# A change to a kernel

A Trainium2 kernel in Tile for eight cores. Each change is traced through the code before it is run; then its result is given, and at the end why.

## The inputs

From the reference program:

~~~python
D_MODEL = 1024
BATCH = 1
SEQ = 1024
DEPTH = 1
PLE_DIM = 256
NSA_HEADS = 8
NSA_GROUPS = 2
NSA_HPG = NSA_HEADS // NSA_GROUPS
HEAD_DIM = 64
CMP_LEN = 32
CMP_STRIDE = 16
CMP_HIDDEN = 256
SEL_LEN = 64
SEL_TOP = 16
WINDOW = 512
Q_BLOCK = 128
FORCE_SCORE = 1e4
CONV_CH = 512
CONV_WIDTH = 31
D_FF = 2816
FFN_CONV_WIDTH = 3
EPS = 1e-6
NEG = -1e30
NSA_Q = NSA_HEADS * HEAD_DIM
NSA_KV = 3 * 2 * NSA_GROUPS * HEAD_DIM
NSA_GATE = 3 * NSA_HEADS
CONV_IN = 2 * CONV_CH
MERGE = 2 * D_MODEL
N_IN = NSA_Q + NSA_KV + NSA_GATE + CONV_IN + MERGE
IN_SPLITS = (NSA_Q, NSA_Q + NSA_KV, NSA_Q + NSA_KV + NSA_GATE, NSA_Q + NSA_KV + NSA_GATE + CONV_IN)
kernel_name = "hybrid_nsa_conformer_convffn_ple"
~~~

## The kernel

This version passes the check below. Parts that the changes do not touch are left out, as marked.

~~~python
from concourse import mybir
import concourse.bass as bass
import contextlib
BF = mybir.dt.bfloat16
F32 = mybir.dt.float32
ALU = mybir.AluOpType
AF = mybir.ActivationFunctionType
AX = mybir.AxisListType
NEG = -1e30
EPS = 1e-6
G = [list(range(8))]
ALL = ("core_a", "core_b", "hbm")
KB = 1024
OFF = {
    "wzm": 0, "u2a": 0, "fa": 0, "wpg": 16 * KB, "won": 32 * KB, "wco": 40 * KB, "wout": 48 * KB, "wup": 64 * KB,
    "wpl": 75 * KB, "wdn": 79 * KB,
    "uT": 79 * KB, "w1k": 95 * KB, "w1v": 103 * KB, "wA": 111 * KB, "rawk": 120 * KB + 512, "rawv": 122 * KB + 512, "th": 124 * KB + 512,
    "xt": 127 * KB, "pts": 127 * KB, "ptw": 143 * KB, "xs0": 143 * KB, "xs1": 145 * KB, "junk": 147 * KB, "ptc": 153 * KB,
    "qa0": 155 * KB, "qa1": 157 * KB, "qa2": 159 * KB, "ka_s": 161 * KB, "ka_w": 163 * KB,
    "h1": 127 * KB, "h2": 131 * KB, "ct00": 135 * KB, "ct01": 137 * KB, "ct10": 139 * KB, "ct11": 141 * KB,
    "ge0": 143 * KB, "ge1": 145 * KB, "hs0": 147 * KB, "hs1": 149 * KB, "vb0": 151 * KB, "vb1": 153 * KB + 64,
    "hr0": 155 * KB + 128, "hr1": 157 * KB + 128, "hr2": 159 * KB + 128, "gth": 161 * KB + 128, "fin": 163 * KB + 128,
# ... lines 23 to 25 left out
}
def input_shard_spec():
    return {
        "p": (None, None, ALL, None),
        "conv_w": (None, None, ALL),
        "conv_b": (None, ALL),
    }
def kernel(tc, ins, outs):
    nc = tc.nc
    V, S, P, T = nc.vector, nc.scalar, nc.gpsimd, nc.tensor
    pid = nc.partition_id()
    grp = pid // 4
    st = contextlib.ExitStack()
    with st:
        cst = st.enter_context(tc.sbuf_pool(name="cst", bufs=1))
        mm = st.enter_context(tc.sbuf_pool(name="mm", bufs=1))
        def at(name, shape, dtype=BF):
            return mm.tile(shape, dtype, name=name, offset=OFF[name])
        def load(out, in_):
            nc.sync.dma_start(out=out, in_=in_)
        def rows(ap):
            return ap[(slice(None),) * len(ap.shape)].flatten().rearrange("(k p) -> k p", p=128)
        def wview(key):
            return ins[key][0].rearrange("(k p) n -> p k n", p=128)
        def exchange(out, in_, **kw):
            with tc.collective(replica_groups=G, shared_outs=[out], sems=1) as cc:
                (recv,) = cc.sems
                inc = cc.remote_dma_broadcast_einops(out, in_, remote_sem=recv, **kw)
                cc.wait_inc(recv, inc, acquire=[out])
        w_in = wview("w_in")
        gm = cst.tile([8, 128], BF, name="gm")
        load(gm[:], rows(ins["g_mix"]))
        xt = at("xt", [128, 8, 1024])
        for t in range(8):
            load(xt[:, t, :], ins["x"][0, t * 128:(t + 1) * 128, :])
        wA = at("wA", [128, 8, 600])
        def kvcol(j):
            return bass.ds(grp * 64 + (512 + j * 128), 64)
        for (o, c, n) in ((0, bass.ds(pid * 64, 64), 64), (64, kvcol(0), 64), (128, kvcol(2), 64), (192, kvcol(1), 64),
                          (256, kvcol(4), 64), (320, bass.ds(pid * 64 + 1304, 64), 64), (384, bass.ds(pid * 64 + 1816, 64), 64),
                          (448, kvcol(3), 64), (512, kvcol(5), 64), (576, slice(1280, 1304), 24)):
            load(wA[:, :, o:o + n], w_in[:, :, c])
        w1, w2 = {}, {}
        for kv in "kv":
# ... lines 70 to 73 left out
            w2[kv] = cst.tile([128, 2, 64], BF, name="w2" + kv)
            load(w2[kv][:], ins[f"w_cmp_{kv}2"][0].rearrange("(m p) n -> p m n", p=128))
        ident = cst.tile([128, 128], BF, name="ident")
        P.memset(ident[:], 0.0)
        P.affine_select(out=ident[:], in_=ident[:], pattern=[[-1, 128]], compare_op=ALU.not_equal, fill=1.0, base=0, channel_multiplier=1)
        mhalf = cst.tile([128, 1], F32, name="mhalf")
        P.memset(mhalf[:], -0.5)
        stg = cst.tile([72, 128], BF, name="stg")
        cw = cst.tile([32, 128], BF, name="cw")
        w4 = cst.tile([4, 2, 352], BF, name="w4")
        pl_ = nc.gpsimd.dma_start
        pl_(out=stg[40:56, :], in_=rows(ins["cmp_pos_k"]))
        pl_(out=stg[56:72, :], in_=rows(ins["cmp_pos_v"]))
        pl_(out=cw[0:31, :].rearrange("p (a b) -> p a b", a=2), in_=ins["conv_w"][0].unsqueeze(1).to_broadcast([31, 2, 64]))
        pl_(out=cw[31:32, :].rearrange("p (a b) -> p a b", a=2), in_=ins["conv_b"][:, :].unsqueeze(1).to_broadcast([1, 2, 64]))
        pl_(out=stg[24:28, :], in_=rows(ins["conv_ln_g"]))
        pl_(out=stg[28:32, :], in_=rows(ins["conv_ln_b"]))
        pl_(out=stg[32:40, :], in_=rows(ins["b_conv_out"]))
        pl_(out=stg[8:16, :], in_=rows(ins["g_ffn"]))
        pl_(out=stg[16:24, :], in_=rows(ins["g_ple"]))
        for gv in range(2):
            sl = bass.ds(pid * 352 + gv * 2816, 352)
            pl_(out=w4[0:3, gv, :], in_=ins["ffn_conv_w"][0, :, sl])
            pl_(out=w4[3:4, gv, :], in_=ins["ffn_conv_b"][:, sl])
        pl_(out=stg[0:8, :], in_=rows(ins["g_mix"]))
        wzm = at("wzm", [128, 8, 2048])
        for k in range(8):
            load(wzm[:, k, :], w_in[:, k, 2328:4376])
        def wtile(key, name, k0, n=1024):
            t = at(name, [128, k0, n])
            for k in range(0, k0, 2):
                load(t[:, k:k + 2, :], wview(key)[:, k:k + 2, :])
            return t
        wco = wtile("w_conv_out", "wco", 4)
        won = wtile("w_o_nsa", "won", 4)
        wout = wtile("w_out", "wout", 8)
        xo = cst.tile([128, 1024], BF, name="xo")
        load(xo[:], ins["x"][0, bass.ds(pid * 128, 128), :])
        pown = cst.tile([128, 256], BF, name="pown")
        load(pown[:], ins["p"][0, 0])
        wpl = wtile("w_ple", "wpl", 2)
        wup = at("wup", [128, 8, 704])
        for gv in range(2):
            for k in (0, 4):
                load(wup[:, k:k + 4, gv * 352:gv * 352 + 352], wview("w_up")[:, k:k + 4, bass.ds(pid * 352 + gv * 2816, 352)])
        mcaus = cst.tile([128, 128], BF, name="mcaus")
        P.memset(mcaus[:], 0.0)
        P.affine_select(out=mcaus[:], in_=mcaus[:], pattern=[[-1, 128]], compare_op=ALU.is_ge, fill=NEG, base=0, channel_multiplier=1)
        mwin = cst.tile([128, 128], BF, name="mwin")
        P.memset(mwin[:], 0.0)
        P.affine_select(out=mwin[:], in_=mwin[:], pattern=[[1, 128]], compare_op=ALU.is_gt, fill=NEG, base=0, channel_multiplier=-1)
        mcmp = cst.tile([128, 8, 63], BF, name="mcmp")
        P.memset(mcmp[:], 0.0)
        P.affine_select(out=mcmp[:], in_=mcmp[:], pattern=[[128, 8], [-16, 63]], compare_op=ALU.is_ge, fill=NEG, base=-31, channel_multiplier=1)
        nident = cst.tile([128, 128], BF, name="nident")
        P.tensor_scalar(out=nident[:], in0=ident[:], scalar1=-1.0, scalar2=None, op0=ALU.mult)
        def rstd_of(dst, src, mul, eps=EPS):
            tmp = cst.tile([128, 1], F32, name="rs_tmp", bufs=4)
            V.tensor_scalar(out=tmp[:], in0=src, scalar1=mul, scalar2=eps, op0=ALU.mult, op1=ALU.add)
            P.tensor_tensor(out=dst, in0=tmp[:], in1=mhalf[:], op=ALU.pow)
        psa = contextlib.ExitStack()
        pa = psa.enter_context(tc.psum_pool(name="pa", bufs=1))
        def bk(name, tag, dt=F32):
            return pa.tile([128, 512 if dt == F32 else 1024], dt, name=name, tag=tag, bufs={"m": 3, "s": 3, "e": 2}[tag])
        gmp = bk("gmp", "e", BF)
        T.transpose(gmp[:, 0:8], gm[:], ident[0:8, 0:8])
        gmT = cst.tile([128, 8], F32, name="gmT")
        V.tensor_copy(gmT[:], gmp[:, 0:8])
        uT = at("uT", [128, 8, 1024])
        ssq = cst.tile([128, 8], F32, name="ssq")
        rstd = cst.tile([128, 8], F32, name="rstd")
        junk = at("junk", [128, 1024])
        xs_ = [at("xs0", [128, 1024]), at("xs1", [128, 1024])]
        for t in range(8):
            S.activation(out=junk[:], in_=xt[:, t, :], func=AF.Square, accum_out=ssq[:, t:t + 1])
            rstd_of(rstd[:, t:t + 1], ssq[:, t:t + 1], 1.0 / 1024)
            xs = xs_[t % 2]
            V.tensor_scalar(out=xs[:], in0=xt[:, t, :], scalar1=rstd[:, t:t + 1], scalar2=None, op0=ALU.mult)
            tp = bk("tp", "s", BF)
            for k in range(8):
                T.transpose(tp[:, k * 128:(k + 1) * 128], xs[:, k * 128:(k + 1) * 128], ident[:])
            V.tensor_copy(uT[:, :, t * 128:(t + 1) * 128], tp[:].rearrange("p (k t) -> p k t", k=8))
        qa = [at(f"qa{b}", [65, 1024]) for b in range(3)]
        ka_s = at("ka_s", [65, 1024])
        ka_w = at("ka_w", [65, 1024])
        ka_c = cst.tile([65, 64], BF, name="ka_c")
        raw = {kv: at("raw" + kv, [128, 1024]) for kv in "kv"}
        th = at("th", [128, 1024])
        cP = cst.tile([128, 528], BF, name="cP")
        va = {b: cst.tile([128, 8, 65], BF, name="va" + b) for b in "sw"}
        vc = cst.tile([63, 65], BF, name="vc")
        P.memset(ka_s[64:65, :], 1.0)
        P.memset(ka_w[64:65, :], 1.0)
        P.memset(ka_c[64:65, :], 1.0)
        P.memset(cP[:, 0:16], 0.0)
        for b in "sw":
            P.memset(va[b][:, :, 64:65], 1.0)
        P.memset(vc[:, 64:65], 1.0)
        scaled = set()
        def scale_w(o, n):
            for k in range(8):
                V.tensor_scalar(out=wA[:, k, o:o + n], in0=wA[:, k, o:o + n], scalar1=gmT[:, k:k + 1], scalar2=None, op0=ALU.mult)
        def proj(col, n, h, p0=0):
            dst = bk("pj", "m")
            for k in range(8):
                T.matmul(dst[p0:p0 + n, :], lhsT=wA[:, k, col:col + n], rhs=uT[:, k, h * 512:(h + 1) * 512], start=(k == 0), stop=(k == 7))
            return dst
        scale_w(0, 256)
        for h in range(2):
            c = slice(h * 512, h * 512 + 512)
            t1 = proj(0, 128, h)
            S.mul(qa[0][0:64, c], t1[0:64, :], 0.125)
            V.tensor_copy(raw["k"][0:64, c], t1[64:128, :])
            if h == 0:
                S.copy(raw["k"][64:128, 0:511], t1[64:128, 1:512])
            else:
                S.copy(raw["k"][64:128, 511:1023], t1[64:128, :])
            t2 = proj(128, 128, h)
            V.tensor_copy(ka_s[0:64, c], t2[0:64, :])
            V.tensor_copy(raw["v"][0:64, c], t2[64:128, :])
            if h == 0:
                S.copy(raw["v"][64:128, 0:511], t2[64:128, 1:512])
            else:
                S.copy(raw["v"][64:128, 511:1023], t2[64:128, :])
        for b in (1, 2):
            P.tensor_copy(qa[b][0:64, :], qa[0][0:64, :])
        scale_w(256, 344)
        t3 = []
        for h in range(2):
            t4 = proj(384, 64, h, p0=64)
            S.activation(out=th[64:128, h * 512:h * 512 + 512], in_=t4[64:128, :], func=AF.Tanh, scale=0.5)
            t3 = proj(256, 128, h)
            V.tensor_copy(ka_w[0:64, h * 512:h * 512 + 512], t3[0:64, :])
            for par in range(2):
                V.scalar_tensor_tensor(out=cP[par * 64:par * 64 + 64, 16 + h * 256:272 + h * 256], in0=th[64:128, h * 512 + par:h * 512 + 512:2],
                                       scalar=1.0, in1=t3[64:128, par::2], op0=ALU.add, op1=ALU.mult)
        ka = {"s": ka_s, "w": ka_w}
        QI = {"c": 0, "s": 1, "w": 2}
        mx = {b: cst.tile([128, 8, 2], F32, name="mx" + b) for b in "csw"}
        for b in "csw":
            P.memset(mx[b][:], NEG)
        pt = {"s": at("pts", [128, 8, 1024]), "w": at("ptw", [128, 8, 640])}
        ptc = at("ptc", [63, 1024])
        def rowmax(b, i):
            sl = slice(i * 128, i * 128 + 128)
            if b == "c":
                sc = bk("sc", "s")
                T.matmul(sc[:, 0:63], lhsT=qa[0][0:64, sl], rhs=ka_c[0:64, 0:63], start=True, stop=False)
                T.matmul(sc[:, 0:63], lhsT=ident[:], rhs=mcmp[:, i, :], start=False, stop=True)
                V.reduce_max(out=mx["c"][:, i, 0:1], in_=sc[:, 0:63], axis=AX.X)
                return
            j0 = max(0, i - 4) if b == "w" else 0
            n = (i + 1 - j0) * 128
            for ci, c0 in enumerate(range(0, n, 512)):
                c1 = min(n, c0 + 512)
                masks = []
                if c1 == n:
                    masks.append((n - 128 - c0, mcaus))
                if b == "w" and i >= 4 and c0 == 0:
                    masks.append((0, mwin))
                sp = bk("sp", "s")
                T.matmul(sp[:, 0:c1 - c0], lhsT=qa[0][0:64, sl], rhs=ka[b][0:64, j0 * 128 + c0:j0 * 128 + c1], start=True, stop=not masks)
                for mi, (o, mk) in enumerate(masks):
                    T.matmul(sp[:, o:o + 128], lhsT=ident[:], rhs=mk[:], start=False, stop=mi == len(masks) - 1)
                V.reduce_max(out=mx[b][:, i, ci:ci + 1], in_=sp[:, 0:c1 - c0], axis=AX.X)
        def maxrow(b, h):
            mb_ = cst.tile([128, 4], BF, name="mb_", bufs=3)
            V.scalar_tensor_tensor(out=mb_[:], in0=mx[b][:, h * 4:h * 4 + 4, 0], scalar=-1e20, in1=mx[b][:, h * 4:h * 4 + 4, 1], op0=ALU.max, op1=ALU.max)
            mp = bk("mp", "e")
            for i in range(4):
                T.matmul(mp[64:65, i * 128:i * 128 + 128], lhsT=mb_[:, i:i + 1], rhs=nident[:], start=True, stop=True)
            S.copy(qa[QI[b]][64:65, h * 512:h * 512 + 512], mp[64:65, :])
        def expT(b, h):
            q = qa[QI[b]]
            if b == "c":
                cp = bk("cp", "e")
                T.matmul(cp[0:63, :], lhsT=ka_c[:, 0:63], rhs=q[:, h * 512:h * 512 + 512], start=True, stop=False)
                for i in range(4):
                    T.matmul(cp[0:63, i * 128:i * 128 + 128], lhsT=mcmp[:, h * 4 + i, :], rhs=ident[:], start=False, stop=i == 3)
                S.activation(out=ptc[:, h * 512:h * 512 + 512], in_=cp[0:63, :], func=AF.Exp)
                return
            for j in range(4 * h + 4):
                q0 = max(j * 128, h * 512)
                q1 = h * 512 + 512
                if b == "w":
                    q1 = min(q1, j * 128 + 640)
                n = q1 - q0
                if n <= 0:
                    continue
                masks = []
                if q0 == j * 128:
                    masks.append((0, mcaus))
                if b == "w" and q1 == j * 128 + 640:
                    masks.append((n - 128, mwin))
                ep = bk("ep", "e")
                T.matmul(ep[:, 0:n], lhsT=ka[b][:, j * 128:j * 128 + 128], rhs=q[:, q0:q1], start=True, stop=not masks)
                for mi, (o, mk) in enumerate(masks):
                    T.matmul(ep[:, o:o + 128], lhsT=mk[:], rhs=ident[:], start=False, stop=mi == len(masks) - 1)
                S.activation(out=pt[b][:, j, q0 - j * 128:q1 - j * 128], in_=ep[:, 0:n], func=AF.Exp)
        osend = cst.tile([128, 8, 64], BF, name="osend")
        gts = cst.tile([128, 8, 3], F32, name="gts")
        def pvsum(i):
            pv = bk("pv", "m")
            o3 = pv[:, 0:195].rearrange("p (b c) -> p b c", b=3)
            T.matmul(o3[:, 0, :], lhsT=ptc[:, i * 128:i * 128 + 128], rhs=vc[:], start=True, stop=True)
            for bi, b, j0 in ((1, "s", 0), (2, "w", max(0, i - 4))):
                for j in range(j0, i + 1):
                    o = (i - j) * 128
                    T.matmul(o3[:, bi, :], lhsT=pt[b][:, j, o:o + 128], rhs=va[b][:, j, :], start=(j == j0), stop=(j == i))
            fac = cst.tile([128, 3], F32, name="fac", bufs=2)
            V.tensor_scalar(out=fac[:], in0=o3[:, :, 64], scalar1=1e-30, scalar2=None, op0=ALU.max)
            V.reciprocal(fac[:], fac[:])
            V.tensor_mul(fac[:], fac[:], gts[:, i, :])
            ot = cst.tile([128, 64], F32, name="ot", bufs=2)
            V.tensor_scalar(out=ot[:], in0=o3[:, 0, 0:64], scalar1=fac[:, 0:1], scalar2=None, op0=ALU.mult)
            V.scalar_tensor_tensor(out=ot[:], in0=o3[:, 1, 0:64], scalar=fac[:, 1:2], in1=ot[:], op0=ALU.mult, op1=ALU.add)
            V.scalar_tensor_tensor(out=osend[:, i, :], in0=o3[:, 2, 0:64], scalar=fac[:, 2:3], in1=ot[:], op0=ALU.mult, op1=ALU.add)
# ... lines 291 to 309 left out
        FT = ((0, 128), (128, 128), (256, 96))
        for gv in range(2):
# ... lines 312 to 314 left out
        vec = cst.tile([128, 72], F32, name="vec")
        V.tensor_copy(vec[:], vecp[:, 0:72])
        cwT = cst.tile([128, 32], F32, name="cwT")
        V.tensor_copy(cwT[:], vecp[:, 128:160])
        fcw = cst.tile([128, 24], F32, name="fcw")
        for gv in range(2):
# ... lines 321 to 323 left out
        posb16 = cst.tile([128, 32], BF, name="posb16")
        V.tensor_copy(posb16[:], vecp[:, 40:72])
        lnh = cst.tile([128, 8], F32, name="lnh")
        V.tensor_scalar(out=lnh[:], in0=vec[:, 24:32], scalar1=0.5, scalar2=None, op0=ALU.mult)
        gt = cst.tile([128, 8, 3], F32, name="gt")
        for t0, n in ((0, 3), (3, 3), (6, 2)):
            vp = bk("vp", "m")
            v3 = vp[:, 0:n * 152].rearrange("p (t c) -> p t c", c=152)
            for i in range(n):
                t = t0 + i
                for k in range(8):
                    T.matmul(v3[:, i, :], lhsT=uT[:, k, t * 128:(t + 1) * 128], rhs=wA[:, k, 448:600], start=(k == 0), stop=(k == 7))
            V.tensor_copy(va["s"][:, t0:t0 + n, 0:64], v3[:, :, 0:64])
            S.copy(va["w"][:, t0:t0 + n, 0:64], v3[:, :, 64:128])
            v4 = v3[:, :, 128:152].rearrange("p t (j h) -> p t j h", h=8)
            S.activation(out=gt[:, t0:t0 + n, :].unsqueeze(3), in_=v4[:, :, :, bass.ds(pid, 1)], func=AF.Tanh, scale=0.5)
        V.tensor_scalar(out=gts[:], in0=gt[:], scalar1=0.5, scalar2=0.5, op0=ALU.mult, op1=ALU.add)
        for ki, kv in enumerate("kv"):
# ... lines 342 to 349 left out
            pb = cst.tile([128, 2], F32, name="pb", bufs=2)
            V.tensor_copy(pb[:], hp[:, 63:128:64])
            xh = cst.tile([128, 2, 63], F32, name="xh", bufs=2)
            for half in range(2):
                S.activation(out=xh[:, half, :], in_=hp[:, half * 64:half * 64 + 63], func=AF.Identity, bias=pb[:, half:half + 1])
            x2 = cst.tile([128, 2, 63], F32, name="x2", bufs=2)
# ... lines 356 to 360 left out
            hid = cst.tile([128, 2, 64], BF, name="hidc", bufs=2)
# ... lines 362 to 377 left out
        uo = cst.tile([128, 8, 128], BF, name="uo")
        V.tensor_tensor(out=uo[:], in0=uT[:, :, bass.ds(pid * 128, 128)], in1=gmT[:].unsqueeze(2).to_broadcast([128, 8, 128]), op=ALU.mult)
        wexp = cst.tile([128, 16, 2], F32, name="wexp")
        P.memset(wexp[:], 0.0)
        for (p0, d0, d1, j, c0) in ((0, 0, 16, 0, 0), (0, 1, 16, 1, 1), (64, 0, 15, 0, 1), (64, 0, 16, 1, 0)):
            P.tensor_scalar(out=wexp[p0:p0 + 64, d0:d1, j], in0=cwT[p0:p0 + 64, c0:c0 + 2 * (d1 - d0) - 1:2], scalar1=0.5, scalar2=None, op0=ALU.mult)
        i2 = cst.tile([128, 64], F32, name="i2")
        P.tensor_add(i2[:], ident[:, 0:64], ident[:, 64:128])
        wd = cst.tile([128, 16, 2, 64], BF, name="wd")
        P.tensor_tensor(out=wd[:].rearrange("p a b c -> p (a b) c"),
                        in0=wexp[:].rearrange("p a b -> p (a b)").unsqueeze(2).to_broadcast([128, 32, 64]),
                        in1=i2[:].unsqueeze(1).to_broadcast([128, 32, 64]), op=ALU.mult)
        cvp = bk("cvp", "m")
        for d in range(16):
            T.matmul(cvp[:], lhsT=wd[:, d].rearrange("p a b -> p (a b)"), rhs=cP[:, 1 + d:513 + d], start=(d == 0), stop=(d == 15))
        cT = cst.tile([64, 1024], BF, name="cT")
        for par in range(2):
            S.activation(out=cT[:, par::2], in_=cvp[par * 64:par * 64 + 64, :], func=AF.Identity, bias=cwT[par * 64:par * 64 + 64, 31:32])
        crec = cst.tile([64, 8, 128], BF, name="crec")
# ... lines 397 to 399 left out
        orec = cst.tile([128, 8, 64], BF, name="orec")
        exchange(orec[:], osend[:], rearrange="R p S f -> S p R f")
        tg = cst.tile([128, 16, 128], BF, name="tg")
        for q4 in (2, 3, 0, 1):
            zp = bk("zp", "m")
            for m in range(4):
                for k in range(8):
                    c = q4 * 512 + m * 128
                    T.matmul(zp[:, m * 128:m * 128 + 128], lhsT=wzm[:, k, c:c + 128], rhs=uo[:, k, :], start=(k == 0), stop=(k == 7))
            S.activation(out=tg[:, q4 * 4:q4 * 4 + 4, :].rearrange("p a b -> p (a b)"), in_=zp[:], func=AF.Tanh, scale=0.5)
        ctp = bk("ctp", "m", BF)
        for r in range(8):
            T.transpose(ctp[:, r * 64:r * 64 + 64], crec[:, r, :], ident[0:64, 0:64])
        cs = cst.tile([128, 512], BF, name="cs")
        V.tensor_copy(cs[:], ctp[:, 0:512])
        stats = cst.tile([128, V.BN_STATS_DIM], F32, name="stats")
        V.bn_stats(out=stats[:], in_=cs[:])
        mv = cst.tile([128, V.BN_AGGR_DIM], F32, name="mv")
        V.bn_aggr(out=mv[:], in_=stats[:])
        lr = cst.tile([128, 1], F32, name="lr")
        rstd_of(lr[:], mv[:, 1:2], 1.0)
        cn = cst.tile([128, 512], BF, name="cn")
        V.tensor_scalar(out=cn[:], in0=cs[:], scalar1=mv[:, 0:1], scalar2=lr[:], op0=ALU.subtract, op1=ALU.mult)
        cnp = bk("cnp", "m", BF)
        for k in range(4):
            T.transpose(cnp[:, k * 128:k * 128 + 128], cn[:, k * 128:k * 128 + 128], ident[:])
        yh = cst.tile([128, 4, 128], F32, name="yh")
        for k in range(4):
            V.tensor_scalar(out=yh[:, k, :], in0=cnp[:, k * 128:k * 128 + 128], scalar1=lnh[:, k:k + 1], scalar2=lnh[:, 4 + k:5 + k], op0=ALU.mult, op1=ALU.add)
        thc = cst.tile([128, 4, 128], BF, name="thc")
        S.activation(out=thc[:], in_=yh[:], func=AF.Tanh)
        ca = cst.tile([128, 4, 128], BF, name="ca")
        V.scalar_tensor_tensor(out=ca[:], in0=thc[:], scalar=1.0, in1=yh[:], op0=ALU.add, op1=ALU.mult)
        mb = cst.tile([128, 8, 128], BF, name="mb")
        for hf in range(2):
            yp = bk("yp", "m")
# ... lines 436 to 440 left out
            yb = cst.tile([128, 4, 128], BF, name="yb", bufs=2)
# ... lines 442 to 445 left out
        psa.close()
        pb_ = st.enter_context(tc.psum_pool(name="pb", bufs=1, reuse_waits="tile"))
        def b1(name, dt=F32):
            return pb_.tile([128, 512 if dt == F32 else 1024], dt, name=name, tag="b1", bufs=2)
        def acc(name):
            return [pb_.tile([128, 512], F32, name=name + str(i), tag=f"acc{i}") for i in range(2)]
# ... lines 452 to 458 left out
        pT = cst.tile([128, 2, 128], BF, name="pT")
# ... lines 460 to 467 left out
        of = orec[:].rearrange("p r f -> p (r f)")
# ... lines 469 to 473 left out
        for hf in range(2):
# ... lines 475 to 482 left out
        sq1 = cst.tile([128, 2], F32, name="sq1")
# ... lines 484 to 490 left out
        def rs_of(sq, name, f=1.0):
            s1 = cst.tile([128, 1], F32, name=name + "s")
            V.tensor_add(s1[:], sq[:, 0:1], sq[:, 1:2])
            r = cst.tile([128, 1], F32, name=name)
            rstd_of(r[:], s1[:], f / 1024, f * EPS)
            return r
        r1 = rs_of(sq1, "r1")
        u2a = at("u2a", [128, 2, 8, 4, 128])
        for hf in range(2):
# ... lines 500 to 519 left out
        for i, (o, n) in enumerate(FT):
            cv = []
            vps = {}
            for gv in range(2):
                vps[gv] = [pb_.tile([128, 512], F32, name="vup", tag="v", bufs=4) for _ in range(2)]
# ... lines 525 to 551 left out
        sq2 = cst.tile([128, 2], F32, name="sq2")
# ... lines 553 to 557 left out
        for hf in range(2):
# ... lines 559 to 570 left out
        r2 = rs_of(sq2, "r2", 4.0)
# ... lines 572 to 574 left out
        sq3 = cst.tile([128, 2], F32, name="sq3")
# ... lines 576 to 593 left out
~~~

## The check

Each version is built for the chip and then run in the instruction-level simulator with its race detector on. The run must end, and the outputs must be finite and agree with the reference within bounds. A version can fail by a data race, a semaphore race, a deadlock, NaN or inf, wrong values, a read of memory that it has not written, or a refusal by the build. The simulator fills memory that was never written with NaN and refuses most reads of bytes that still belong to an earlier tile. Tile gives a tile its slot at its first write; tiles of one tag take their slots in the order in which the code first writes them, while other ready work may be reordered; a deadlock over slots is found when the kernel is built.

## Change 1, to the kernel above

~~~diff
--- before.py
+++ after.py
@@ -14,9 +14,9 @@
 OFF = {
     "wzm": 0, "u2a": 0, "fa": 0, "wpg": 16 * KB, "won": 32 * KB, "wco": 40 * KB, "wout": 48 * KB, "wup": 64 * KB,
     "wpl": 75 * KB, "wdn": 79 * KB,
-    "uT": 79 * KB, "w1k": 95 * KB, "w1v": 103 * KB, "wA": 111 * KB, "rawk": 120 * KB + 512, "rawv": 122 * KB + 512, "th": 124 * KB + 512,
-    "xt": 127 * KB, "pts": 127 * KB, "ptw": 143 * KB, "xs0": 143 * KB, "xs1": 145 * KB, "junk": 147 * KB, "ptc": 153 * KB,
-    "qa0": 155 * KB, "qa1": 157 * KB, "qa2": 159 * KB, "ka_s": 161 * KB, "ka_w": 163 * KB,
+    "w1k": 79 * KB, "w1v": 87 * KB, "rawk": 95 * KB, "rawv": 97 * KB, "wcv": 99 * KB,
+    "rec2": 0, "crv": 4 * KB, "s2": 6 * KB, "s3": 10 * KB, "sc": 13 * KB, "th": 15 * KB, "xs": 16 * KB, "junk": 18 * KB, "s1": 20 * KB,
+    "wat": 127 * KB, "pts": 127 * KB, "ptw": 143 * KB, "ptc": 153 * KB, "rec": 155 * KB,
     "h1": 127 * KB, "h2": 131 * KB, "ct00": 135 * KB, "ct01": 137 * KB, "ct10": 139 * KB, "ct11": 141 * KB,
     "ge0": 143 * KB, "ge1": 145 * KB, "hs0": 147 * KB, "hs1": 149 * KB, "vb0": 151 * KB, "vb1": 153 * KB + 64,
     "hr0": 155 * KB + 128, "hr1": 157 * KB + 128, "hr2": 159 * KB + 128, "gth": 161 * KB + 128, "fin": 163 * KB + 128,
@@ -34,7 +34,6 @@
     nc = tc.nc
     V, S, P, T = nc.vector, nc.scalar, nc.gpsimd, nc.tensor
     pid = nc.partition_id()
-    grp = pid // 4
     st = contextlib.ExitStack()
     with st:
         cst = st.enter_context(tc.sbuf_pool(name="cst", bufs=1))
@@ -53,18 +52,43 @@
                 inc = cc.remote_dma_broadcast_einops(out, in_, remote_sem=recv, **kw)
                 cc.wait_inc(recv, inc, acquire=[out])
         w_in = wview("w_in")
+        xo = cst.tile([128, 1024], BF, name="xo")
+        load(xo[:], ins["x"][0, bass.ds(pid * 128, 128), :])
         gm = cst.tile([8, 128], BF, name="gm")
         load(gm[:], rows(ins["g_mix"]))
-        xt = at("xt", [128, 8, 1024])
-        for t in range(8):
-            load(xt[:, t, :], ins["x"][0, t * 128:(t + 1) * 128, :])
-        wA = at("wA", [128, 8, 600])
-        def kvcol(j):
-            return bass.ds(grp * 64 + (512 + j * 128), 64)
-        for (o, c, n) in ((0, bass.ds(pid * 64, 64), 64), (64, kvcol(0), 64), (128, kvcol(2), 64), (192, kvcol(1), 64),
-                          (256, kvcol(4), 64), (320, bass.ds(pid * 64 + 1304, 64), 64), (384, bass.ds(pid * 64 + 1816, 64), 64),
-                          (448, kvcol(3), 64), (512, kvcol(5), 64), (576, slice(1280, 1304), 24)):
-            load(wA[:, :, o:o + n], w_in[:, :, c])
+        wat = at("wat", [128, 8, 1304])
+        for k in range(0, 8, 2):
+            load(wat[:, k:k + 2, 0:512], w_in[:, k:k + 2, 0:512])
+        for j in (2, 4):
+            c = slice(512 + j * 128, 640 + j * 128)
+            load(wat[:, :, c], w_in[:, :, c])
+        for c in (slice(512, 768), slice(896, 1024), slice(1152, 1304)):
+            load(wat[:, :, c], w_in[:, :, c])
+        ident = cst.tile([128, 128], BF, name="ident")
+        P.memset(ident[:], 0.0)
+        P.affine_select(out=ident[:], in_=ident[:], pattern=[[-1, 128]], compare_op=ALU.not_equal, fill=1.0, base=0, channel_multiplier=1)
+        mhalf = cst.tile([128, 1], F32, name="mhalf")
+        P.memset(mhalf[:], -0.5)
+        wcv = at("wcv", [128, 8, 1024])
+        for k in range(0, 8, 2):
+            load(wcv[:, k:k + 2, :], w_in[:, k:k + 2, 1304:2328])
+        stg = cst.tile([72, 128], BF, name="stg")
+        cw = cst.tile([32, 128], BF, name="cw")
+        w4 = cst.tile([4, 2, 352], BF, name="w4")
+        load(stg[40:56, :], rows(ins["cmp_pos_k"]))
+        load(stg[56:72, :], rows(ins["cmp_pos_v"]))
+        load(cw[0:31, :].rearrange("p (a b) -> p a b", a=2), ins["conv_w"][0].unsqueeze(1).to_broadcast([31, 2, 64]))
+        load(cw[31:32, :].rearrange("p (a b) -> p a b", a=2), ins["conv_b"][:, :].unsqueeze(1).to_broadcast([1, 2, 64]))
+        load(stg[24:28, :], rows(ins["conv_ln_g"]))
+        load(stg[28:32, :], rows(ins["conv_ln_b"]))
+        load(stg[32:40, :], rows(ins["b_conv_out"]))
+        load(stg[8:16, :], rows(ins["g_ffn"]))
+        load(stg[16:24, :], rows(ins["g_ple"]))
+        for gv in range(2):
+            sl = bass.ds(pid * 352 + gv * 2816, 352)
+            load(w4[0:3, gv, :], ins["ffn_conv_w"][0, :, sl])
+            load(w4[3:4, gv, :], ins["ffn_conv_b"][:, sl])
+        load(stg[0:8, :], rows(ins["g_mix"]))
         w1, w2 = {}, {}
         for kv in "kv":
             w1[kv] = at("w1" + kv, [128, 16, 256])
@@ -73,32 +97,10 @@
                 load(w1[kv][:, i * 8:i * 8 + 8, :], src[:, i * 8:i * 8 + 8, :])
             w2[kv] = cst.tile([128, 2, 64], BF, name="w2" + kv)
             load(w2[kv][:], ins[f"w_cmp_{kv}2"][0].rearrange("(m p) n -> p m n", p=128))
-        ident = cst.tile([128, 128], BF, name="ident")
-        P.memset(ident[:], 0.0)
-        P.affine_select(out=ident[:], in_=ident[:], pattern=[[-1, 128]], compare_op=ALU.not_equal, fill=1.0, base=0, channel_multiplier=1)
-        mhalf = cst.tile([128, 1], F32, name="mhalf")
-        P.memset(mhalf[:], -0.5)
-        stg = cst.tile([72, 128], BF, name="stg")
-        cw = cst.tile([32, 128], BF, name="cw")
-        w4 = cst.tile([4, 2, 352], BF, name="w4")
-        pl_ = nc.gpsimd.dma_start
-        pl_(out=stg[40:56, :], in_=rows(ins["cmp_pos_k"]))
-        pl_(out=stg[56:72, :], in_=rows(ins["cmp_pos_v"]))
-        pl_(out=cw[0:31, :].rearrange("p (a b) -> p a b", a=2), in_=ins["conv_w"][0].unsqueeze(1).to_broadcast([31, 2, 64]))
-        pl_(out=cw[31:32, :].rearrange("p (a b) -> p a b", a=2), in_=ins["conv_b"][:, :].unsqueeze(1).to_broadcast([1, 2, 64]))
-        pl_(out=stg[24:28, :], in_=rows(ins["conv_ln_g"]))
-        pl_(out=stg[28:32, :], in_=rows(ins["conv_ln_b"]))
-        pl_(out=stg[32:40, :], in_=rows(ins["b_conv_out"]))
-        pl_(out=stg[8:16, :], in_=rows(ins["g_ffn"]))
-        pl_(out=stg[16:24, :], in_=rows(ins["g_ple"]))
-        for gv in range(2):
-            sl = bass.ds(pid * 352 + gv * 2816, 352)
-            pl_(out=w4[0:3, gv, :], in_=ins["ffn_conv_w"][0, :, sl])
-            pl_(out=w4[3:4, gv, :], in_=ins["ffn_conv_b"][:, sl])
-        pl_(out=stg[0:8, :], in_=rows(ins["g_mix"]))
-        wzm = at("wzm", [128, 8, 2048])
-        for k in range(8):
-            load(wzm[:, k, :], w_in[:, k, 2328:4376])
+        wzm = at("wzm", [128, 4, 8, 512])
+        for q4 in (2, 3, 0, 1):
+            for k in (0, 4):
+                load(wzm[:, q4, k:k + 4, :], w_in[:, k:k + 4, 2328 + q4 * 512:2840 + q4 * 512])
         def wtile(key, name, k0, n=1024):
             t = at(name, [128, k0, n])
             for k in range(0, k0, 2):
@@ -107,8 +109,6 @@
         wco = wtile("w_conv_out", "wco", 4)
         won = wtile("w_o_nsa", "won", 4)
         wout = wtile("w_out", "wout", 8)
-        xo = cst.tile([128, 1024], BF, name="xo")
-        load(xo[:], ins["x"][0, bass.ds(pid * 128, 128), :])
         pown = cst.tile([128, 256], BF, name="pown")
         load(pown[:], ins["p"][0, 0])
         wpl = wtile("w_ple", "wpl", 2)
@@ -134,91 +134,95 @@
         psa = contextlib.ExitStack()
         pa = psa.enter_context(tc.psum_pool(name="pa", bufs=1))
         def bk(name, tag, dt=F32):
-            return pa.tile([128, 512 if dt == F32 else 1024], dt, name=name, tag=tag, bufs={"m": 3, "s": 3, "e": 2}[tag])
+            return pa.tile([128, 512 if dt == F32 else 1024], dt, name=name, tag=tag, bufs={"m": 2, "s": 3, "e": 2, "z": 1}[tag])
         gmp = bk("gmp", "e", BF)
         T.transpose(gmp[:, 0:8], gm[:], ident[0:8, 0:8])
         gmT = cst.tile([128, 8], F32, name="gmT")
         V.tensor_copy(gmT[:], gmp[:, 0:8])
-        uT = at("uT", [128, 8, 1024])
-        ssq = cst.tile([128, 8], F32, name="ssq")
-        rstd = cst.tile([128, 8], F32, name="rstd")
+        ssq = cst.tile([128, 1], F32, name="ssq")
+        rstd = cst.tile([128, 1], F32, name="rstd")
         junk = at("junk", [128, 1024])
-        xs_ = [at("xs0", [128, 1024]), at("xs1", [128, 1024])]
-        for t in range(8):
-            S.activation(out=junk[:], in_=xt[:, t, :], func=AF.Square, accum_out=ssq[:, t:t + 1])
-            rstd_of(rstd[:, t:t + 1], ssq[:, t:t + 1], 1.0 / 1024)
-            xs = xs_[t % 2]
-            V.tensor_scalar(out=xs[:], in0=xt[:, t, :], scalar1=rstd[:, t:t + 1], scalar2=None, op0=ALU.mult)
+        S.activation(out=junk[:], in_=xo[:], func=AF.Square, accum_out=ssq[:])
+        rstd_of(rstd[:], ssq[:], 1.0 / 1024)
+        xs = at("xs", [128, 1024])
+        V.tensor_scalar(out=xs[:], in0=xo[:], scalar1=rstd[:], scalar2=None, op0=ALU.mult)
+        uo = cst.tile([128, 8, 128], BF, name="uo")
+        for hf in range(2):
             tp = bk("tp", "s", BF)
-            for k in range(8):
-                T.transpose(tp[:, k * 128:(k + 1) * 128], xs[:, k * 128:(k + 1) * 128], ident[:])
-            V.tensor_copy(uT[:, :, t * 128:(t + 1) * 128], tp[:].rearrange("p (k t) -> p k t", k=8))
-        qa = [at(f"qa{b}", [65, 1024]) for b in range(3)]
-        ka_s = at("ka_s", [65, 1024])
-        ka_w = at("ka_w", [65, 1024])
+            for k in range(4):
+                T.transpose(tp[:, k * 128:(k + 1) * 128], xs[:, (hf * 4 + k) * 128:(hf * 4 + k + 1) * 128], ident[:])
+            V.tensor_tensor(out=uo[:, hf * 4:hf * 4 + 4, :], in0=tp[:, 0:512].rearrange("p (k t) -> p k t", k=4),
+                            in1=gmT[:, hf * 4:hf * 4 + 4].unsqueeze(2).to_broadcast([128, 4, 128]), op=ALU.mult)
+        rec = at("rec", [65, 8, 5, 128])
+        rec2 = at("rec2", [64, 8, 256])
+        rec3 = cst.tile([128, 8, 136], BF, name="rec3")
+        s1 = at("s1", [64, 8, 384])
+        s2 = at("s2", [64, 8, 256])
+        s3 = at("s3", [128, 8, 136])
+        raw = {kv: at("raw" + kv, [128, 1024]) for kv in "kv"}
+        cP = cst.tile([128, 528], BF, name="cP")
         ka_c = cst.tile([65, 64], BF, name="ka_c")
-        raw = {kv: at("raw" + kv, [128, 1024]) for kv in "kv"}
-        th = at("th", [128, 1024])
-        cP = cst.tile([128, 528], BF, name="cP")
-        va = {b: cst.tile([128, 8, 65], BF, name="va" + b) for b in "sw"}
         vc = cst.tile([63, 65], BF, name="vc")
-        P.memset(ka_s[64:65, :], 1.0)
-        P.memset(ka_w[64:65, :], 1.0)
+        P.memset(s3[:, :, 64:130:65], 1.0)
+        P.memset(rec[64:65, :, 1:3, :], 1.0)
         P.memset(ka_c[64:65, :], 1.0)
         P.memset(cP[:, 0:16], 0.0)
-        for b in "sw":
-            P.memset(va[b][:, :, 64:65], 1.0)
         P.memset(vc[:, 64:65], 1.0)
-        scaled = set()
-        def scale_w(o, n):
+        def proj(name, tag, w, cols):
+            ps = bk(name, tag)
             for k in range(8):
-                V.tensor_scalar(out=wA[:, k, o:o + n], in0=wA[:, k, o:o + n], scalar1=gmT[:, k:k + 1], scalar2=None, op0=ALU.mult)
-        def proj(col, n, h, p0=0):
-            dst = bk("pj", "m")
-            for k in range(8):
-                T.matmul(dst[p0:p0 + n, :], lhsT=wA[:, k, col:col + n], rhs=uT[:, k, h * 512:(h + 1) * 512], start=(k == 0), stop=(k == 7))
-            return dst
-        scale_w(0, 256)
+                for m, c in enumerate(cols):
+                    T.matmul(ps[:, m * 128:m * 128 + 128], lhsT=w[:, k, c:c + 128], rhs=uo[:, k, :], start=(k == 0 and m == 0),
+                             stop=(k == 7 and m == len(cols) - 1))
+            return ps
+        pq = proj("pq", "m", wat, (0, 128, 256, 384))
+        pk = proj("pk", "m", wat, (768, 1024))
+        S.mul(s1[:, 0::2, 0:128], pq[0:64, :].rearrange("p (m t) -> p m t", m=4), 0.125)
+        V.tensor_scalar(out=s1[:, 1::2, 0:128], in0=pq[64:128, :].rearrange("p (m t) -> p m t", m=4), scalar1=0.125, scalar2=None, op0=ALU.mult)
+        S.copy(s1[:, 0:4, 128:384], pk[0:64, 0:256].unsqueeze(1).to_broadcast([64, 4, 256]))
+        V.tensor_copy(s1[:, 4:8, 128:384], pk[64:128, 0:256].unsqueeze(1).to_broadcast([64, 4, 256]))
+        pv_ = bk("pvv", "s")
+        for k in range(8):
+            T.matmul(pv_[:, 0:128], lhsT=uo[:, k, :], rhs=wat[:, k, 896:1024], start=(k == 0), stop=False)
+            T.matmul(pv_[:, 128:280], lhsT=uo[:, k, :], rhs=wat[:, k, 1152:1304], start=False, stop=(k == 7))
+        th24 = cst.tile([128, 24], F32, name="th24")
+        S.activation(out=th24[:], in_=pv_[:, 256:280], func=AF.Tanh, scale=0.5)
+        for b in range(2):
+            eng = (S.copy, V.tensor_copy)[b]
+            eng(s3[:, :, b * 65:b * 65 + 64].rearrange("p (g h) c -> p g h c", g=2),
+                pv_[:, b * 128:b * 128 + 128].rearrange("p (g c) -> p g c", g=2).unsqueeze(2).to_broadcast([128, 2, 4, 64]))
+        V.tensor_scalar(out=s3[:, :, 130:136].bitcast(F32), in0=th24[:].rearrange("p (j s) -> p s j", j=3), scalar1=0.5, scalar2=0.5, op0=ALU.mult, op1=ALU.add)
+        pc = proj("pc", "m", wat, (512, 640))
+        S.copy(s2[:, 0:4, :], pc[0:64, 0:256].unsqueeze(1).to_broadcast([64, 4, 256]))
+        V.tensor_copy(s2[:, 4:8, :], pc[64:128, 0:256].unsqueeze(1).to_broadcast([64, 4, 256]))
+        with tc.collective(replica_groups=G, shared_outs=[rec[0:64, :, 0:3, :], rec2[:], rec3[:]], sems=3) as cc:
+            for sem, o, i in zip(cc.sems, (rec[0:64, :, 0:3, :].rearrange("p r a t -> p r (a t)"), rec3[:], rec2[:]), (s1[:], s3[:], s2[:])):
+                inc = cc.remote_dma_broadcast_einops(o, i, remote_sem=sem, rearrange="R p S f -> S p R f")
+                cc.wait_inc(sem, inc, acquire=[o])
+        pval = proj("pval", "m", wcv, (0, 128, 256, 384))
+        pgt = proj("pgt", "z", wcv, (512, 640, 768, 896))
+        th = at("th", [128, 512])
+        S.activation(out=th[:], in_=pgt[:], func=AF.Tanh, scale=0.5)
+        sc_ = at("sc", [64, 8, 128])
         for h in range(2):
-            c = slice(h * 512, h * 512 + 512)
-            t1 = proj(0, 128, h)
-            S.mul(qa[0][0:64, c], t1[0:64, :], 0.125)
-            V.tensor_copy(raw["k"][0:64, c], t1[64:128, :])
-            if h == 0:
-                S.copy(raw["k"][64:128, 0:511], t1[64:128, 1:512])
-            else:
-                S.copy(raw["k"][64:128, 511:1023], t1[64:128, :])
-            t2 = proj(128, 128, h)
-            V.tensor_copy(ka_s[0:64, c], t2[0:64, :])
-            V.tensor_copy(raw["v"][0:64, c], t2[64:128, :])
-            if h == 0:
-                S.copy(raw["v"][64:128, 0:511], t2[64:128, 1:512])
-            else:
-                S.copy(raw["v"][64:128, 511:1023], t2[64:128, :])
-        for b in (1, 2):
-            P.tensor_copy(qa[b][0:64, :], qa[0][0:64, :])
-        scale_w(256, 344)
-        t3 = []
-        for h in range(2):
-            t4 = proj(384, 64, h, p0=64)
-            S.activation(out=th[64:128, h * 512:h * 512 + 512], in_=t4[64:128, :], func=AF.Tanh, scale=0.5)
-            t3 = proj(256, 128, h)
-            V.tensor_copy(ka_w[0:64, h * 512:h * 512 + 512], t3[0:64, :])
-            for par in range(2):
-                V.scalar_tensor_tensor(out=cP[par * 64:par * 64 + 64, 16 + h * 256:272 + h * 256], in0=th[64:128, h * 512 + par:h * 512 + 512:2],
-                                       scalar=1.0, in1=t3[64:128, par::2], op0=ALU.add, op1=ALU.mult)
-        ka = {"s": ka_s, "w": ka_w}
-        QI = {"c": 0, "s": 1, "w": 2}
+            r = slice(h * 64, h * 64 + 64)
+            V.scalar_tensor_tensor(out=sc_[:, h::2, :], in0=th[r, :].rearrange("p (m t) -> p m t", m=4), scalar=1.0,
+                                   in1=pval[r, :].rearrange("p (m t) -> p m t", m=4), op0=ALU.add, op1=ALU.mult)
+        crv = at("crv", [64, 8, 128])
+        exchange(crv[:], sc_[:], rearrange="R p S f -> S p R f")
+        for a in (3, 4):
+            P.tensor_copy(rec[0:64, :, a, :], rec[0:64, :, 0, :])
+        KI = {"s": 1, "w": 2}
+        QI = {"s": 0, "w": 3, "c": 4}
         mx = {b: cst.tile([128, 8, 2], F32, name="mx" + b) for b in "csw"}
         for b in "csw":
             P.memset(mx[b][:], NEG)
         pt = {"s": at("pts", [128, 8, 1024]), "w": at("ptw", [128, 8, 640])}
         ptc = at("ptc", [63, 1024])
         def rowmax(b, i):
-            sl = slice(i * 128, i * 128 + 128)
             if b == "c":
                 sc = bk("sc", "s")
-                T.matmul(sc[:, 0:63], lhsT=qa[0][0:64, sl], rhs=ka_c[0:64, 0:63], start=True, stop=False)
+                T.matmul(sc[:, 0:63], lhsT=rec[0:64, i, 0, :], rhs=ka_c[0:64, 0:63], start=True, stop=False)
                 T.matmul(sc[:, 0:63], lhsT=ident[:], rhs=mcmp[:, i, :], start=False, stop=True)
                 V.reduce_max(out=mx["c"][:, i, 0:1], in_=sc[:, 0:63], axis=AX.X)
                 return
@@ -232,7 +236,7 @@
                 if b == "w" and i >= 4 and c0 == 0:
                     masks.append((0, mwin))
                 sp = bk("sp", "s")
-                T.matmul(sp[:, 0:c1 - c0], lhsT=qa[0][0:64, sl], rhs=ka[b][0:64, j0 * 128 + c0:j0 * 128 + c1], start=True, stop=not masks)
+                T.matmul(sp[:, 0:c1 - c0], lhsT=rec[0:64, i, 0, :], rhs=rec[0:64, j0 + c0 // 128:j0 + c1 // 128, KI[b], :], start=True, stop=not masks)
                 for mi, (o, mk) in enumerate(masks):
                     T.matmul(sp[:, o:o + 128], lhsT=ident[:], rhs=mk[:], start=False, stop=mi == len(masks) - 1)
                 V.reduce_max(out=mx[b][:, i, ci:ci + 1], in_=sp[:, 0:c1 - c0], axis=AX.X)
@@ -242,12 +246,12 @@
             mp = bk("mp", "e")
             for i in range(4):
                 T.matmul(mp[64:65, i * 128:i * 128 + 128], lhsT=mb_[:, i:i + 1], rhs=nident[:], start=True, stop=True)
-            S.copy(qa[QI[b]][64:65, h * 512:h * 512 + 512], mp[64:65, :])
+            S.copy(rec[64:65, h * 4:h * 4 + 4, QI[b], :], mp[64:65, :].rearrange("p (i t) -> p i t", i=4))
         def expT(b, h):
-            q = qa[QI[b]]
+            q = rec[:, :, QI[b], :]
             if b == "c":
                 cp = bk("cp", "e")
-                T.matmul(cp[0:63, :], lhsT=ka_c[:, 0:63], rhs=q[:, h * 512:h * 512 + 512], start=True, stop=False)
+                T.matmul(cp[0:63, :], lhsT=ka_c[:, 0:63], rhs=q[:, h * 4:h * 4 + 4, :], start=True, stop=False)
                 for i in range(4):
                     T.matmul(cp[0:63, i * 128:i * 128 + 128], lhsT=mcmp[:, h * 4 + i, :], rhs=ident[:], start=False, stop=i == 3)
                 S.activation(out=ptc[:, h * 512:h * 512 + 512], in_=cp[0:63, :], func=AF.Exp)
@@ -266,12 +270,11 @@
                 if b == "w" and q1 == j * 128 + 640:
                     masks.append((n - 128, mwin))
                 ep = bk("ep", "e")
-                T.matmul(ep[:, 0:n], lhsT=ka[b][:, j * 128:j * 128 + 128], rhs=q[:, q0:q1], start=True, stop=not masks)
+                T.matmul(ep[:, 0:n], lhsT=rec[:, j, KI[b], :], rhs=q[:, q0 // 128:q1 // 128, :], start=True, stop=not masks)
                 for mi, (o, mk) in enumerate(masks):
                     T.matmul(ep[:, o:o + 128], lhsT=mk[:], rhs=ident[:], start=False, stop=mi == len(masks) - 1)
                 S.activation(out=pt[b][:, j, q0 - j * 128:q1 - j * 128], in_=ep[:, 0:n], func=AF.Exp)
         osend = cst.tile([128, 8, 64], BF, name="osend")
-        gts = cst.tile([128, 8, 3], F32, name="gts")
         def pvsum(i):
             pv = bk("pv", "m")
             o3 = pv[:, 0:195].rearrange("p (b c) -> p b c", b=3)
@@ -279,11 +282,11 @@
             for bi, b, j0 in ((1, "s", 0), (2, "w", max(0, i - 4))):
                 for j in range(j0, i + 1):
                     o = (i - j) * 128
-                    T.matmul(o3[:, bi, :], lhsT=pt[b][:, j, o:o + 128], rhs=va[b][:, j, :], start=(j == j0), stop=(j == i))
+                    T.matmul(o3[:, bi, :], lhsT=pt[b][:, j, o:o + 128], rhs=rec3[:, j, (bi - 1) * 65:bi * 65], start=(j == j0), stop=(j == i))
             fac = cst.tile([128, 3], F32, name="fac", bufs=2)
             V.tensor_scalar(out=fac[:], in0=o3[:, :, 64], scalar1=1e-30, scalar2=None, op0=ALU.max)
             V.reciprocal(fac[:], fac[:])
-            V.tensor_mul(fac[:], fac[:], gts[:, i, :])
+            V.tensor_mul(fac[:], fac[:], rec3[:, i, 130:136].bitcast(F32))
             ot = cst.tile([128, 64], F32, name="ot", bufs=2)
             V.tensor_scalar(out=ot[:], in0=o3[:, 0, 0:64], scalar1=fac[:, 0:1], scalar2=None, op0=ALU.mult)
             V.scalar_tensor_tensor(out=ot[:], in0=o3[:, 1, 0:64], scalar=fac[:, 1:2], in1=ot[:], op0=ALU.mult, op1=ALU.add)
@@ -325,19 +328,12 @@
         V.tensor_copy(posb16[:], vecp[:, 40:72])
         lnh = cst.tile([128, 8], F32, name="lnh")
         V.tensor_scalar(out=lnh[:], in0=vec[:, 24:32], scalar1=0.5, scalar2=None, op0=ALU.mult)
-        gt = cst.tile([128, 8, 3], F32, name="gt")
-        for t0, n in ((0, 3), (3, 3), (6, 2)):
-            vp = bk("vp", "m")
-            v3 = vp[:, 0:n * 152].rearrange("p (t c) -> p t c", c=152)
-            for i in range(n):
-                t = t0 + i
-                for k in range(8):
-                    T.matmul(v3[:, i, :], lhsT=uT[:, k, t * 128:(t + 1) * 128], rhs=wA[:, k, 448:600], start=(k == 0), stop=(k == 7))
-            V.tensor_copy(va["s"][:, t0:t0 + n, 0:64], v3[:, :, 0:64])
-            S.copy(va["w"][:, t0:t0 + n, 0:64], v3[:, :, 64:128])
-            v4 = v3[:, :, 128:152].rearrange("p t (j h) -> p t j h", h=8)
-            S.activation(out=gt[:, t0:t0 + n, :].unsqueeze(3), in_=v4[:, :, :, bass.ds(pid, 1)], func=AF.Tanh, scale=0.5)
-        V.tensor_scalar(out=gts[:], in0=gt[:], scalar1=0.5, scalar2=0.5, op0=ALU.mult, op1=ALU.add)
+        for ki, kv in enumerate("kv"):
+            r2 = rec2[:, :, ki * 128:ki * 128 + 128]
+            V.tensor_copy(raw[kv][0:64, :].rearrange("p (r t) -> p r t", r=8), r2)
+            P.tensor_copy(raw[kv][64:128, 0:1023], raw[kv][0:64, 1:1024])
+        for par in range(2):
+            V.tensor_copy(cP[par * 64:par * 64 + 64, 16:528], crv[:].rearrange("p r t -> p (r t)")[:, par::2])
         for ki, kv in enumerate("kv"):
             hp = bk("hp", "m")
             for half in range(2):
@@ -375,8 +371,6 @@
         for h in range(2):
             maxrow("c", h)
             expT("c", h)
-        uo = cst.tile([128, 8, 128], BF, name="uo")
-        V.tensor_tensor(out=uo[:], in0=uT[:, :, bass.ds(pid * 128, 128)], in1=gmT[:].unsqueeze(2).to_broadcast([128, 8, 128]), op=ALU.mult)
         wexp = cst.tile([128, 16, 2], F32, name="wexp")
         P.memset(wexp[:], 0.0)
         for (p0, d0, d1, j, c0) in ((0, 0, 16, 0, 0), (0, 1, 16, 1, 1), (64, 0, 15, 0, 1), (64, 0, 16, 1, 0)):
@@ -387,7 +381,7 @@
         P.tensor_tensor(out=wd[:].rearrange("p a b c -> p (a b) c"),
                         in0=wexp[:].rearrange("p a b -> p (a b)").unsqueeze(2).to_broadcast([128, 32, 64]),
                         in1=i2[:].unsqueeze(1).to_broadcast([128, 32, 64]), op=ALU.mult)
-        cvp = bk("cvp", "m")
+        cvp = bk("cvp", "z")
         for d in range(16):
             T.matmul(cvp[:], lhsT=wd[:, d].rearrange("p a b -> p (a b)"), rhs=cP[:, 1 + d:513 + d], start=(d == 0), stop=(d == 15))
         cT = cst.tile([64, 1024], BF, name="cT")
@@ -401,13 +395,12 @@
         exchange(orec[:], osend[:], rearrange="R p S f -> S p R f")
         tg = cst.tile([128, 16, 128], BF, name="tg")
         for q4 in (2, 3, 0, 1):
-            zp = bk("zp", "m")
+            zp = bk("zp", "z")
             for m in range(4):
                 for k in range(8):
-                    c = q4 * 512 + m * 128
-                    T.matmul(zp[:, m * 128:m * 128 + 128], lhsT=wzm[:, k, c:c + 128], rhs=uo[:, k, :], start=(k == 0), stop=(k == 7))
+                    T.matmul(zp[:, m * 128:m * 128 + 128], lhsT=wzm[:, q4, k, m * 128:m * 128 + 128], rhs=uo[:, k, :], start=(k == 0), stop=(k == 7))
             S.activation(out=tg[:, q4 * 4:q4 * 4 + 4, :].rearrange("p a b -> p (a b)"), in_=zp[:], func=AF.Tanh, scale=0.5)
-        ctp = bk("ctp", "m", BF)
+        ctp = bk("ctp", "z", BF)
         for r in range(8):
             T.transpose(ctp[:, r * 64:r * 64 + 64], crec[:, r, :], ident[0:64, 0:64])
         cs = cst.tile([128, 512], BF, name="cs")
@@ -420,7 +413,7 @@
         rstd_of(lr[:], mv[:, 1:2], 1.0)
         cn = cst.tile([128, 512], BF, name="cn")
         V.tensor_scalar(out=cn[:], in0=cs[:], scalar1=mv[:, 0:1], scalar2=lr[:], op0=ALU.subtract, op1=ALU.mult)
-        cnp = bk("cnp", "m", BF)
+        cnp = bk("cnp", "z", BF)
         for k in range(4):
             T.transpose(cnp[:, k * 128:k * 128 + 128], cn[:, k * 128:k * 128 + 128], ident[:])
         yh = cst.tile([128, 4, 128], F32, name="yh")
@@ -432,7 +425,7 @@
         V.scalar_tensor_tensor(out=ca[:], in0=thc[:], scalar=1.0, in1=yh[:], op0=ALU.add, op1=ALU.mult)
         mb = cst.tile([128, 8, 128], BF, name="mb")
         for hf in range(2):
-            yp = bk("yp", "m")
+            yp = bk("yp", "z")
             for m in range(4):
                 c = (hf * 4 + m) * 128
                 for k in range(4):
~~~

### Trace

1. The diff in order.
- OFF: drops `uT`, `wA`, `xt`, `xs0/1`, `qa*`, `ka_*`. Moves `w1k/w1v/rawk/rawv/th/junk`. Adds `wcv`, `wat`, `rec`, and a row of scratch from byte 0: `rec2, crv, s2, s3, sc, th, xs, junk, s1`. `"wzm": 0` is kept.
- Loads: `xo` first, whole-width `wat` and `wcv`, small vectors moved to the sync queue, `wzm` reshaped to [128,4,8,512].
- PSUM: tag `m` drops from 3 to 2, and `z` with 1 buffer is new.
- Front end: each core normalises its own 128 rows, projects all heads, and sends s1/s3/s2 into rec/rec3/rec2 with 3 semaphores. The conv value goes sc to crv.
- Attention: reads `rec`, `rec3`. raw and cP are rebuilt from rec2, crv.
- Tail: cvp, zp, ctp, cnp, yp use tag `z`; `wzm` is indexed by q4.

2. PSUM banks. 2+3+2+1 = 8 one-bank slots, which is exactly the PSUM. The code's `z` order is pgt, cvp, zp (four times), ctp, cnp, yp. Each is read by an ACT or DVE instruction placed before the next, so one slot suffices as printed.

3. Accumulation in `proj`: does one `start` per bank hold for four column blocks? At k=0, m=0 the start clears the whole bank's bits. For k=0, m=1..3 there is no start, the bits are clear, and each block overwrites; k=1..7 add. The Trainium skill's PSUM page describes this idiom for disjoint columns. `pv_` does the same, with 0:128 starting and 128:280 following. Sound.

4. Columns. `wat` 0:512 is q; 512, 640 are raw k, v; 768, 1024 are the selected and window keys; 896 and 1152:1304 are values and gates. The loads cover 0:512, 768:896, 1024:1152, 512:768, 896:1024, 1152:1304, which is all 1304. Head 2m sits on partitions 0:64 and 2m+1 on 64:128, matching `s1[:, 0::2]` and `1::2`. Heads 0..3 get group 0, matching the removed `pid // 4`.

5. Gates. `s3[:, :, 130:136]` is 12 bytes, three F32, at byte 260 of a 272-byte row, so 4-byte aligned. `th24` viewed "p (j s) -> p s j" gives [128,8,3]. The ones are at 64:130:65, which is columns 64 and 129. The rec3 slices 0:65 and 65:130 carry them. Consistent.

6. `rec` is [65,8,5,128]. Slot 0 is q for "s", 3 and 4 are copies for "w" and "c". Row 64 of slots 1, 2 is memset; row 64 of 0, 3, 4 comes from `maxrow`. All rows are written before `expT` reads 65 partitions. Matmul slices such as `rec[0:64, j0 + c0 // 128:j0 + c1 // 128, KI[b], :]` have whole 128-steps: at i=0, 0:1; at i=7 "s", 0:4 and 4:8.

7. `raw[kv][64:128, 0:1023]` is now copied by GpSimd from partitions 0:64. Each Q7 core ordinarily works on its own 16 partitions; whether a copy with a partition offset is accepted is not stated by the Trainium skill. Left open, not counted. Column 1023 of the upper half is not written, as in the removed copies (511:1023); the matmuls that read `raw` lie in omitted lines.

8. Offsets above 79 KB. wcv is 16 KB, 99 to 115. wat is 8·1304·2 = 20864 bytes from 127 KB, overlapping pts and ptw. Its reads (pq, pk, pv_, pc) do not depend on pt, and pt is written later in code by expT. That order is natural. rec is 10240 bytes, 155 to 165 KB; `hr0`.. come later.

9. Offsets from 0. wzm is 4·8·512·2 = 32768 bytes: 0 to 32 KB. rec2 is 0 to 4 KB, crv 4 to 6, s2 6 to 10, s3 10 to 12.125, sc 13 to 15, th 15 to 16, xs 16 to 18, junk 18 to 20, s1 20 to 26. Every scratch tile lies inside wzm. Which is written first?

10. In code, `load(wzm[:, q4, k:k + 4, :], ...)` stands before `S.activation(out=junk[:], in_=xo[:], ...)`, before `xs`, and before all the others. The wzm loads read only an input, so they wait for nothing. wzm's last reads are the zp matmuls, `lhsT=wzm[:, q4, k, m * 128:m * 128 + 128], rhs=uo[:, k, :]`, much later in code.

11. With wzm holding 0 to 32 KB, the first write of xs at 16 KB needs wzm released, hence the zp matmuls. Those read `uo`, which comes from transposes of `xs`. So xs waits on zp, and zp on xs: a cycle. junk enters it too, through ssq and rstd.

12. Can reordering avoid it? The tiles have different tags; whether a ready scratch write might get in first is left open. `P.memset(s3[:, :, 64:130:65], 1.0)` needs no input; suppose it could take 10 KB before the wzm loads, which queue behind some 35 other loads on sync. Then wzm would wait for s3's send. But th, sc and crv come after s3's send in code. If wzm takes the region between, `th` waits for zp, zp's `z` slot comes after cvp in code, cvp needs cP, cP needs crv, and crv needs sc and th. That closes another cycle. Only a schedule holding wzm back until crv and rec2 are released would escape; no printed line demands it, and the code's order is the opposite.

13. Might wzm be elsewhere? The visible entry is `"wzm": 0`; OFF's last lines are not printed, but the changed lines do not move it. If bytes were shared with no slot wait, the scratch would overwrite the weights and zp would read foreign bytes, also a failure.

14. Remaining: `exchange` of sc and the three-semaphore collective each name one semaphore per transfer and wait on its own `inc`. Nothing there adds a semaphore race.

15. Forecast. The dominant fault is scratch placed inside the live wzm range with wzm loaded first in code: slot waits in a cycle, to be found when the kernel is built. A pass would need the scheduler to write all the scratch before the earlier, ready loads. The alternative failure is a read of another tile's bytes, less likely.

Verdict before the run: it deadlocks (chance of passing: 20 in 100).

### Result

The version deadlocked.

~~~text
concourse.bass_interp.DeadlockException: Deadlock detected!
Tile rec2_236 (needed by I-347, InstRemoteDMABroadcastHostgenTriggerAnt from kernel.py::198) is waiting for a slot of tag 'offset=0 bytes=4096 bufs=1 align_bytes=32' of pool 'mm' (bufs=1); live tiles on the bytes of that tag's free slots: wzm_160.
Tile s3_240 (needed by I-246, InstMemset from kernel.py::166) is waiting for a slot of tag 'offset=10240 bytes=2176 bufs=1 align_bytes=32' of pool 'mm' (bufs=1); live tiles on the bytes of that tag's free slots: wzm_160.
Tile junk_215 (needed by I-216, InstActivation from kernel.py::145) is waiting for a slot of tag 'offset=18432 bytes=2048 bufs=1 align_bytes=32' of pool 'mm' (bufs=1); live tiles on the bytes of that tag's free slots: wzm_160.
Tile gfin_1457 (needed by I-1458, InstDMACopy from kernel.py::44) is waiting for a slot of tag 'offset=47104 bytes=2048 bufs=1 align_bytes=32' of pool 'mm' (bufs=1); live tiles on the bytes of that tag's free slots: wco_169.
If tiles on the same bytes must be live at the same time, give one of them other bytes, for example with offset= or a larger ring window.
Core 0, ins I-218, InstTensorScalarPtr from kernel.py::132 deadlocked waiting for instruction I-216, InstActivation from kernel.py::145 to complete in instruction I-218
Core 0, ins I-219, InstTensorTensor from kernel.py::133 deadlocked waiting for instruction I-218, InstTensorScalarPtr from kernel.py::132 to complete in instruction I-219
Core 0, ins I-221, InstTensorScalarPtr from kernel.py::148 deadlocked waiting for instruction I-219, InstTensorTensor from kernel.py::133 to complete in instruction I-221
Core 0, ins I-224, InstMatmult from kernel.py::153 deadlocked waiting for instruction I-221, InstTensorScalarPtr from kernel.py::148 to complete in instruction I-224
Core 0, ins I-225, InstMatmult from kernel.py::153 deadlocked waiting for instruction I-221, InstTensorScalarPtr from kernel.py::148 to complete in instruction I-225
[cut]
~~~

## Why change 1 failed

Another version passed the same check. Against the failing version (the hunks that bear on the fault; 3 others are left out):

~~~diff
--- before.py
+++ after.py
@@ -97,25 +97,6 @@
                 load(w1[kv][:, i * 8:i * 8 + 8, :], src[:, i * 8:i * 8 + 8, :])
             w2[kv] = cst.tile([128, 2, 64], BF, name="w2" + kv)
             load(w2[kv][:], ins[f"w_cmp_{kv}2"][0].rearrange("(m p) n -> p m n", p=128))
-        wzm = at("wzm", [128, 4, 8, 512])
-        for q4 in (2, 3, 0, 1):
-            for k in (0, 4):
-                load(wzm[:, q4, k:k + 4, :], w_in[:, k:k + 4, 2328 + q4 * 512:2840 + q4 * 512])
-        def wtile(key, name, k0, n=1024):
-            t = at(name, [128, k0, n])
-            for k in range(0, k0, 2):
-                load(t[:, k:k + 2, :], wview(key)[:, k:k + 2, :])
-            return t
-        wco = wtile("w_conv_out", "wco", 4)
-        won = wtile("w_o_nsa", "won", 4)
-        wout = wtile("w_out", "wout", 8)
-        pown = cst.tile([128, 256], BF, name="pown")
-        load(pown[:], ins["p"][0, 0])
-        wpl = wtile("w_ple", "wpl", 2)
-        wup = at("wup", [128, 8, 704])
-        for gv in range(2):
-            for k in (0, 4):
-                load(wup[:, k:k + 4, gv * 352:gv * 352 + 352], wview("w_up")[:, k:k + 4, bass.ds(pid * 352 + gv * 2816, 352)])
         mcaus = cst.tile([128, 128], BF, name="mcaus")
         P.memset(mcaus[:], 0.0)
         P.affine_select(out=mcaus[:], in_=mcaus[:], pattern=[[-1, 128]], compare_op=ALU.is_ge, fill=NEG, base=0, channel_multiplier=1)
@@ -212,6 +196,25 @@
         exchange(crv[:], sc_[:], rearrange="R p S f -> S p R f")
         for a in (3, 4):
             P.tensor_copy(rec[0:64, :, a, :], rec[0:64, :, 0, :])
+        wzm = at("wzm", [128, 4, 8, 512])
+        for q4 in (2, 3, 0, 1):
+            for k in (0, 4):
+                load(wzm[:, q4, k:k + 4, :], w_in[:, k:k + 4, 2328 + q4 * 512:2840 + q4 * 512])
+        def wtile(key, name, k0, n=1024):
+            t = at(name, [128, k0, n])
+            for k in range(0, k0, 2):
+                load(t[:, k:k + 2, :], wview(key)[:, k:k + 2, :])
+            return t
+        wco = wtile("w_conv_out", "wco", 4)
+        won = wtile("w_o_nsa", "won", 4)
+        wout = wtile("w_out", "wout", 8)
+        pown = cst.tile([128, 256], BF, name="pown")
+        load(pown[:], ins["p"][0, 0])
+        wpl = wtile("w_ple", "wpl", 2)
+        wup = at("wup", [128, 8, 704])
+        for gv in range(2):
+            for k in (0, 4):
+                load(wup[:, k:k + 4, gv * 352:gv * 352 + 352], wview("w_up")[:, k:k + 4, bass.ds(pid * 352 + gv * 2816, 352)])
         KI = {"s": 1, "w": 2}
         QI = {"s": 0, "w": 3, "c": 4}
         mx = {b: cst.tile([128, 8, 2], F32, name="mx" + b) for b in "csw"}
~~~

`wzm` at offset 0 is [128, 4, 8, 512] in BF: 32768 bytes per partition, bytes 0 to 32767. The changed OFF puts every scratch tile from `rec2` (0) to `s1` (20 KB) inside it. The `wzm` loads stand first in code and need only an input, so `wzm` takes the bytes; it is released after its last reads, the zp matmuls.

The Square activation into `junk` (I-216, bytes 18432 to 20479) then waits for `wzm`. I-218 and I-219 (`rstd_of`) wait for I-216, I-221 (`xs`) for I-219, and the transposes I-224 and I-225 for I-221. Those make `uo`, which is the zp matmuls' `rhs`. The cycle is junk, rstd, xs, uo, zp, wzm, junk. The message names `wzm_160` as the holder for `rec2`, `s3` and `junk`; the `gfin` wait on `wco` is likely a knock-on.

The rule comes from the message: tiles at overlapping offsets are not live together, and the later first write waits for a slot.

In the passing kernel `wzm` shared its bytes only with `u2a`, `fa` and `wpg` (16 KB) among the printed entries; `xs0`, `xs1` and `junk` lay at 143 KB and above.

The two hunks shown move the weight loads after the scratch's first writes in code, so `wzm` waits for the scratch, which never needs it. That cures the cycle. The build stops while the instructions are being ordered, so no program exists and nothing reaches a chip.

The trace in hindsight. The forecast was right, by the right cause. Steps 9 to 11 decided it: overlapping bytes, `wzm` written first, and the ring through `uo`. Recounted: 32768 bytes for `wzm`, `s3` 2176 bytes from 10240, `s1` 6144 bytes, 8 PSUM banks.

Step 12 left open that the `s3` memset could take its bytes first; the message settles this, with `s3_240` waiting on `wzm_160`. Its count of about 35 earlier loads rests on left-out lines for `w1`; step 2's reader of yp is also left out. The F32 bitcast of step 5 and the partition-shifted Pool copy of step 7 were not run in this version.

To carry over. When scratch tiles are given offsets inside a weight tile that is loaded earlier in code, follow the weight's last reader back to its inputs; if the scratch is among them, the slots wait in a ring.
